# A change to a kernel

A Trainium2 kernel in Tile for eight cores. Each change is traced through the code before it is run; then its result is given, and at the end why.

## The inputs

From the reference program:

~~~python
D_MODEL = 1024
BATCH = 1
SEQ = 256
DEPTH = 2
N_RET_HEADS = 4
RET_QK_DIM = D_MODEL // N_RET_HEADS
RET_V_DIM = 2 * RET_QK_DIM
RET_QK_TOTAL = N_RET_HEADS * RET_QK_DIM
RET_V_TOTAL = N_RET_HEADS * RET_V_DIM
RET_IN_WIDTH = 2 * RET_QK_TOTAL + 2 * RET_V_TOTAL
RET_CHUNK = 128
ROPE_BASE = 10000.0
POOL_WINDOWS = (2, 4, 8, 16)
POOL_GROUPS = len(POOL_WINDOWS)
POOL_GROUP_WIDTH = D_MODEL // POOL_GROUPS
D_FF = ((8 * D_MODEL // 3 + 255) // 256) * 256
N_EXPERTS = 8
TOP_K = 2
D_FF_EXPERT = 7 * D_MODEL // 2
MOE_BLOCK = 256
N_MOD = 6
EPS = 1e-6
N_A = (DEPTH + 1) // 2
N_B = DEPTH // 2
kernel_name = 'hybrid_retention_pool_moe_adaln'
_drawn_inputs = setup_float32
def setup_float32(seed: int = 0) -> dict:
    key = jax.random.key(0)
    ks = jax.random.split(key, 24)
    f32 = jnp.float32
    nrm = lambda k, shape, s: jax.random.normal(k, shape, f32) * s
    D = D_MODEL
    return {
        'x': nrm(ks[0], (BATCH, SEQ, D), 1.0),
        'c': nrm(ks[1], (BATCH, D), 1.0),
        'ada_w': nrm(ks[2], (DEPTH, D, N_MOD * D), 0.5 * D ** -0.5),
        'ada_b': nrm(ks[3], (DEPTH, N_MOD * D), 0.01),
        'norm_gain': 1.0 + nrm(ks[4], (DEPTH, 2, D), 0.05),
        'ret_w_in': nrm(ks[5], (N_A, D, RET_IN_WIDTH), D ** -0.5),
        'ret_gn_gain': 1.0 + nrm(ks[6], (N_A, RET_V_TOTAL), 0.05),
        'ret_w_out': nrm(ks[7], (N_A, RET_V_TOTAL, D), RET_V_TOTAL ** -0.5),
        'ffn_w_gate': nrm(ks[8], (N_A, D, D_FF), D ** -0.5),
        'ffn_w_up': nrm(ks[9], (N_A, D, D_FF), D ** -0.5),
        'ffn_w_down': nrm(ks[10], (N_A, D_FF, D), D_FF ** -0.5),
        'pool_w': nrm(ks[11], (N_B, POOL_GROUPS, POOL_GROUP_WIDTH, POOL_GROUP_WIDTH), POOL_GROUP_WIDTH ** -0.5),
        'pool_b': nrm(ks[12], (N_B, POOL_GROUPS, POOL_GROUP_WIDTH), 0.01),
        'pool_scale': 1.0 + nrm(ks[13], (N_B, D), 0.1),
        'moe_router': nrm(ks[14], (N_B, D, N_EXPERTS), D ** -0.5),
        'moe_w_gate': nrm(ks[15], (N_B, N_EXPERTS, D, D_FF_EXPERT), D ** -0.5),
        'moe_w_up': nrm(ks[16], (N_B, N_EXPERTS, D, D_FF_EXPERT), D ** -0.5),
        'moe_w_down': nrm(ks[17], (N_B, N_EXPERTS, D_FF_EXPERT, D), D_FF_EXPERT ** -0.5),
        'final_norm_gain': 1.0 + nrm(ks[18], (D,), 0.05),
    }
def setup_float32(seed=0):
    import zlib
    import numpy as np
    out = dict(_drawn_inputs(seed))
    spreads = {}
    factors = {'ada_b': 3.062, 'ret_gn_gain': 5.315, 'pool_b': 23.048, 'pool_scale': 2.676}
    for name, (base, spread) in spreads.items():
        noise = np.random.default_rng([zlib.crc32(name.encode()), seed]).standard_normal(out[name].shape)
        drawn = base * np.exp(spread * noise) if base else spread * noise
        out[name] = __import__('jax').numpy.asarray(drawn.astype(out[name].dtype))
    for name, factor in factors.items():
        out[name] = (out[name] * factor).astype(out[name].dtype)
    return out
def setup_inputs():
    return {k: jnp.asarray(v).astype(jnp.bfloat16) for k, v in setup_float32(0).items()}
~~~

## The kernel

This version passes the check below. Parts that the changes do not touch are left out, as marked.

~~~python
import numpy as np
import ml_dtypes
import concourse.bass as bass
from concourse import mybir
A8 = ("core_a", "core_b", "hbm")
BF = mybir.dt.bfloat16
F32 = mybir.dt.float32
ALU = mybir.AluOpType
ACT = mybir.ActivationFunctionType
AX = mybir.AxisListType
G8 = [list(range(8))]
EPS = 1e-6
def input_shard_spec():
    return {
        "ret_gn_gain": (None, A8),
        "ret_w_out": (None, A8, None),
        "ffn_w_gate": (None, None, A8),
        "ffn_w_up": (None, None, A8),
        "ffn_w_down": (None, A8, None),
        "pool_w": (None, ("core_a", "core_b"), None, "hbm"),
        "pool_b": (None, ("core_a", "core_b"), "hbm"),
        "pool_scale": (None, A8),
# ... lines 23 to 27 left out
def _consts():
# ... lines 29 to 33 left out
    ident = np.eye(128)
    lstrict = np.triu(np.ones((128, 128)), 1)
    iota = np.tile(np.arange(128)[None, :], (128, 1))
    zsel = np.zeros((128, 240))
# ... lines 38 to 43 left out
    x3w = np.zeros((128, 2, 192))
# ... lines 45 to 57 left out
        lg = np.log1p(-(2.0 ** (-5.0 - h)))
# ... lines 59 to 69 left out
    return dict(a=f(shared_a), b=f(shared_b), c=f(shared_c), dec=f(dec), band=f(band),
                oh=np.ascontiguousarray(oh.astype(np.float32)))
def kernel(tc, ins, outs):
    E = mybir.EngineType
    with tc.manual_schedule(engines={E.PE, E.Activation, E.DVE, E.Pool, E.SP}):
        _kernel(tc, ins, outs)
def _kernel(tc, ins, outs):
    nc = tc.nc
    E = mybir.EngineType
    C = _consts()
    T = {k: nc.inline_tensor(v, name="cst_" + k) for k, v in C.items()}
    SYNC = mybir.DependencyInfo(mybir.DependencyClass.Sync, mybir.DependencyReason.DATA)
    with (tc.sbuf_pool(name="main", bufs=1) as P, tc.sbuf_pool(name="wts", bufs=18) as W,
          tc.psum_pool(name="ps", bufs=7) as PS):
        def blk():
            return W.tile([128, 4096], BF, tag="w8", name="w8")
        def bank(dtype=F32):
            return PS.tile([128, 512 if dtype == F32 else 1024], dtype, tag="b", name="bk")
        def mm(out, l, r, start, stop):
            nc.tensor.matmul(out, lhsT=l, rhs=r, start=start, stop=stop)
        def tl(shape, dt, name, tag=None, bufs=None):
            if tag is None:
                return P.tile(shape, dt, name=name)
            return P.tile(shape, dt, tag=tag, bufs=bufs, name=name)
        def t1(shape, dt, name):
            return tl(shape, dt, name, "t1", 10)
        def t2(shape, dt, name):
            return tl(shape, dt, name, "t2", 4)
        def th(shape, dt, name):
            return tl(shape, dt, name, "thb", 6)
        V, A, G = nc.vector, nc.scalar, nc.gpsimd
        c8 = tl([8, 128], BF, "c8")
        A.dma_start(out=c8[:], in_=ins["c"].rearrange("o (a f) -> (o a) f", a=8))
        ident = tl([128, 128], BF, "ident")
        A.dma_start(out=ident[:], in_=T["a"][:, :])
        rows = tl([128, 128], BF, "rows")
        G.dma_start(out=rows[0:96], in_=ins["ada_b"].rearrange("l (m f) -> (l m) f", f=128))
        G.dma_start(out=rows[96:128], in_=ins["norm_gain"].rearrange("l j (s f) -> (l j s) f", f=128))
        stream = []
        lim = [4 * 256]
        def sload(out, in_):
            i = nc.sync.dma_start(out=out, in_=in_)
            kb = 2 * int(np.prod(out.shape)) // 1024
            stream.append((i, kb))
            tot = 0
            for n in range(len(stream) - 1, -1, -1):
                tot += stream[n][1]
                if tot > lim[0] and n < len(stream) - 1:
                    tc.add_manual_dep(i.ins, stream[n][0].ins.name, SYNC, reason="stream depth")
                    break
            return i
        def part_(t, o, n, **kw):
            v = t[:, o:o + n]
            return v.rearrange("p (a f) -> p a f", **kw) if kw else v
        def kload(dst, src, pieces):
            n = dst.shape[1]
            st = n // pieces
            for i in range(pieces):
                sload(dst[:, i * st:(i + 1) * st], src[:, i * st:(i + 1) * st])
        adv = [ins["ada_w"][l].rearrange("(kc p) f -> p kc f", p=128) for l in range(2)]
        BX = blk()
# ... lines 131 to 154 left out
        BB = blk()
# ... lines 156 to 162 left out
        BC, BD = blk(), blk()
# ... lines 164 to 185 left out
        lstrict, iota = cc_[:, 0:128], cc_[:, 128:256]
        zsel, qsum = cc_[:, 256:496], cc_[:, 880:1008]
        x3w = cc_[:, 496:880].rearrange("p (h f) -> p h f", h=2)
        qsf = tl([128, 128], F32, "qsf")
        WG = ins["moe_w_gate"][0, 0].rearrange("(kc p) f -> p kc f", p=128)
        WU = ins["moe_w_up"][0, 0].rearrange("(kc p) f -> p kc f", p=128)
        WD = ins["moe_w_down"][0, 0].rearrange("(b p) f -> p b f", p=128)
        NG = 7
        moe_w = []
        def load_moe(g):
            tg, tu, td = (part_(blk(), 0, 4096, a=a) for a in (8, 8, 4))
            if g < 2:
                kload(tg, WG[:, :, g * 512:g * 512 + 512], 8)
                kload(tu, WU[:, :, g * 512:g * 512 + 512], 8)
                for b in range(4):
                    for h in range(2):
                        sload(td[:, b, h * 512:h * 512 + 512], WD[:, g * 4 + b, h * 512:h * 512 + 512])
            else:
                kload(tg, WG[:, :, g * 512:g * 512 + 512], 4)
                kload(tu, WU[:, :, g * 512:g * 512 + 512], 4)
                kload(td, WD[:, g * 4:g * 4 + 4, :], 4)
            moe_w.append((tg, tu, td))
# ... lines 208 to 210 left out
        G.dma_start(out=rows2[0:2], in_=ins["ret_gn_gain"].rearrange("o (b f) -> (o b) f", b=2))
        G.dma_start(out=rows2[2:3], in_=ins["pool_b"].rearrange("o g f -> (o g) f"))
        G.dma_start(out=rows2[3:4], in_=ins["pool_scale"][:, :])
        zz = tl([128, 512], BF, "zz")
        V.memset(zz[:], 0.0)
        ones = tl([128, 128], BF, "ones")
# ... lines 217 to 224 left out
        wm = PS.tile([128, 512], F32, tag="wm", bufs=1, name="wm")
        def warm(n):
            for _ in range(n):
                mm(wm[:], zz[:, 0:128], zz[:], True, True)
        def table(f):
            A.activation(dmy[:], epst[:], f)
        def exchange(items, sems=1):
            outs_ = [it[0] for it in items]
            with tc.collective(replica_groups=G8, shared_outs=outs_, sems=sems) as cc:
                tot = [0] * sems
                dst = [[] for _ in range(sems)]
                for it in items:
                    d, s_, kind, pat = it[:4]
                    k = it[4] if len(it) > 4 else 0
                    tot[k] += cc.remote_dma_broadcast_einops(d, s_, remote_sem=cc.sems[k], **{kind: pat})
                    dst[k].append(d)
                for k in range(sems):
                    cc.wait_inc(cc.sems[k], tot[k], acquire=dst[k])
# ... lines 243 to 250 left out
        V.tensor_copy(out=ccol[:], in_=tp[:, 0:8])
# ... lines 252 to 254 left out
        V.tensor_copy(out=cols[:, 0:128], in_=tp2[:, 0:128])
        warm(3)
        mods = tl([128, 12, 8], F32, "mods")
        modf = mods[:].rearrange("p m s -> p (m s)")
        own = tl([128, 12], F32, "own")
        def mod_mm(ws, name):
            pm = bank()
            i = 0
            for w in ws:
                for b in range(w.shape[2] // 128):
                    for kc in range(8):
                        mm(pm[:, i:i + 1], w[:, kc, b * 128:b * 128 + 128], ccol[:, kc:kc + 1], kc == 0, kc == 7)
                    i += 1
            t = tl([128, i], F32, name)
            V.tensor_copy(out=t[:], in_=pm[:, 0:i])
            r = tl([128, 8, i], F32, name + "r")
            return t, r
        def mod_finish(r, c0, n):
            V.tensor_add(out=modf[:, c0:c0 + 8 * n], in0=r[:].rearrange("p r j -> p (r j)"), in1=cols[:, c0:c0 + 8 * n])
            m0, m1 = c0 // 8, c0 // 8 + n
            V.tensor_copy(out=own[:, m0:m1], in_=mods[:, m0:m1, bass.ds(pidv, 1)].rearrange("p m o -> p (m o)"))
        def acol(l, m, gi, name):
            a = tl([128, 8], F32, name)
            V.scalar_tensor_tensor(out=a[:], in0=mods[:, l * 6 + m], scalar=1.0,
                                   in1=cols[:, 96 + gi * 8:104 + gi * 8], op0=ALU.add, op1=ALU.mult)
            return a
        def pick(a, name):
            o = tl([128, 1], F32, name)
            V.tensor_copy(out=o[:], in_=a[:, bass.ds(pidv, 1)])
            return o
# ... lines 285 to 288 left out
        V.scalar_tensor_tensor(out=sqx[:, 0, 512:1024], in0=xf[:, 0, 512:1024], scalar=1.0, in1=xf[:, 0, 512:1024], op0=ALU.mult, op1=ALU.mult,
                               accum_out=ssh[:, 0:1])
        A.activation(sqx[:, 1, 0:512], xf[:, 1, 0:512], ACT.Square, accum_out=ssq[:, 1:2])
        V.scalar_tensor_tensor(out=sqx[:, 1, 512:1024], in0=xf[:, 1, 512:1024], scalar=1.0, in1=xf[:, 1, 512:1024], op0=ALU.mult, op1=ALU.mult,
                               accum_out=ssh[:, 1:2])
        V.tensor_add(out=ssq[:], in0=ssq[:], in1=ssh[:])
# ... lines 295 to 299 left out
        V.reciprocal(out=rsx[:], in_=sdx[:])
# ... lines 301 to 310 left out
        for kc in range(8):
            src = tps[kc % 4][:, (kc // 4) * 256:(kc // 4) * 256 + 256]
            if kc % 2 == 0:
                V.tensor_scalar(out=hn[:, kc], in0=src, scalar1=a1[:, kc:kc + 1], scalar2=modf[:, kc:kc + 1], op0=ALU.mult, op1=ALU.add)
            else:
                A.activation(hn[:, kc], src, ACT.Identity, scale=a1[:, kc:kc + 1], bias=modf[:, kc:kc + 1])
        table(ACT.Silu)
        bq, bk_, bv0, bv1 = bank(), bank(), bank(), bank()
        qk = t2([128, 2, 2, 256], BF, "qk")
        m1 = t2([128, 2, 2, 256], BF, "m1")
        m2 = t2([128, 2, 2, 256], BF, "m2")
        rq = t2([128, 2, 2, 256], BF, "rq")
        for z, (bb, w) in enumerate(((bq, wq), (bk_, wk))):
            for b in range(2):
                for kc in range(8):
                    mm(bb[:, b * 256:b * 256 + 256], w[:, kc, b * 128:b * 128 + 128], hn[:, kc, :], kc == 0, kc == 7)
            A.copy(out=qk[:, z].rearrange("p a f -> p (a f)"), in_=bb[:])
            V.tensor_mul(out=m1[:, z], in0=qk[:, z], in1=cs[:, 0:2])
            V.tensor_mul(out=m2[:, z], in0=qk[:, z], in1=cs[:, 2:4])
            V.tensor_sub(out=rq[:, z, 0], in0=m1[:, z, 0], in1=m2[:, z, 1])
            V.tensor_add(out=rq[:, z, 1], in0=m2[:, z, 0], in1=m1[:, z, 1])
        vs = t1([128, 2, 256], BF, "vs")
        sg = t1([128, 2, 256], BF, "sg")
        pt = tl([128, 384], BF, "pt")
        for c, bb in enumerate((bv0, bv1)):
            for kc in range(8):
                mm(bb[:], hn[:, kc, c * 128:c * 128 + 128], wvg[:, kc, :], kc == 0, kc == 7)
            V.tensor_copy(out=vs[:, c], in_=bb[:, 0:256])
            A.activation(sg[:, c], bb[:, 256:512], ACT.Silu)
            if c == 0:
                bs = bank()
# ... lines 342 to 347 left out
        bo = [bank(), bank()]
        mm(bo[0][:, 0:256], pt[:, 0:128], vs[:, 0, :], True, True)
        mm(bo[1][:, 0:256], pt[:, 128:256], vs[:, 0, :], True, False)
        mm(bo[1][:, 0:256], pt[:, 256:384], vs[:, 1, :], False, True)
        gst = tl([128, 4], F32, "gst")
        osq = t1([128, 2, 256], BF, "osq")
        for c in range(2):
            V.tensor_reduce(out=gst[:, c:c + 1], in_=bo[c][:, 0:256], axis=AX.X, op=ALU.add)
        for c in range(2):
            A.activation(osq[:, c], bo[c][:, 0:256], ACT.Square, accum_out=gst[:, 2 + c:3 + c])
        table(ACT.Sqrt)
        gsr = tl([128, 8, 4], F32, "gsr")
        mB, mBr = mod_mm([aB], "mB")
        exchange([(gsr[:], gst[:], "repeat", "R p f -> S p R f"),
                  (mBr[:], mB[:], "repeat", "R p f -> S p R f", 1)], sems=2)
        tpx = bank(BF)
        nc.tensor.transpose(tpx[:, 0:4], rows2[:], ident[0:4, 0:4])
        V.tensor_copy(out=cols[:, 128:132], in_=tpx[:, 0:4])
        tp3 = bank(BF)
        for c in range(2):
            nc.tensor.transpose(tp3[:, c * 128:c * 128 + 128], xin[:, c, :], ident[:])
        x0 = tl([128, 256], F32, "x0", "x", 3)
        V.tensor_copy(out=x0[:], in_=tp3[:, 0:256])
        warm(9)
        gsu = tl([128, 4], F32, "gsu")
        V.tensor_add(out=gsu[:], in0=gsr[:, bass.ds(slot0, 1), :].rearrange("p o f -> p (o f)"),
                     in1=gsr[:, bass.ds(slot0 + 1, 1), :].rearrange("p o f -> p (o f)"))
        gm2 = tl([128, 2], F32, "gm2")
        V.scalar_tensor_tensor(out=gm2[:], in0=gsu[:, 0:2], scalar=1.0 / 512 / 512, in1=gsu[:, 0:2], op0=ALU.mult, op1=ALU.mult)
        gva = tl([128, 2], F32, "gva")
        V.scalar_tensor_tensor(out=gva[:], in0=gsu[:, 2:4], scalar=1.0 / 512, in1=gm2[:], op0=ALU.mult, op1=ALU.subtract)
        V.tensor_scalar(out=gva[:], in0=gva[:], scalar1=0.0, scalar2=None, op0=ALU.max)
        gsd = tl([128, 2], F32, "gsd")
        A.activation(gsd[:], gva[:], ACT.Sqrt, bias=epst[:])
        grs = tl([128, 2], F32, "grs")
        V.reciprocal(out=grs[:], in_=gsd[:])
        gnb = tl([128, 2], F32, "gnb")
        V.scalar_tensor_tensor(out=gnb[:], in0=gsu[:, 0:2], scalar=-1.0 / 512, in1=grs[:], op0=ALU.mult, op1=ALU.mult)
        on = t1([128, 2, 256], BF, "on")
        yt = t1([128, 2, 256], BF, "yt")
        y = t1([128, 2, 256], BF, "y")
        A.activation(on[:, 1], bo[1][:, 0:256], ACT.Identity, scale=grs[:, 1:2], bias=gnb[:, 1:2])
        V.tensor_scalar(out=on[:, 0], in0=bo[0][:, 0:256], scalar1=grs[:, 0:1], scalar2=gnb[:, 0:1], op0=ALU.mult, op1=ALU.add)
        by_ = [bank(BF), bank(BF)]
        for c in range(2):
            V.tensor_mul(out=yt[:, c], in0=on[:, c], in1=sg[:, c])
            for b in range(2):
                nc.tensor.transpose(by_[b][:, c * 128:c * 128 + 128], yt[:, c, b * 128:b * 128 + 128], ident[:])
        V.tensor_scalar(out=y[:, 0], in0=by_[0][:, 0:256], scalar1=cols[:, 128:129], scalar2=None, op0=ALU.mult)
        A.activation(y[:, 1], by_[1][:, 0:256], ACT.Copy, scale=cols[:, 129:130])
        mod_finish(mBr, 16, 4)
        a2 = acol(0, 4, 1, "a2")
        a2o = pick(a2, "a2o")
        x0a = t1([128, 256], F32, "x0a")
        V.tensor_scalar(out=x0a[:], in0=x0[:], scalar1=a2o[:], scalar2=None, op0=ALU.mult)
        ga2 = tl([128, 1], F32, "ga2")
        V.tensor_mul(out=ga2[:], in0=own[:, 2:3], in1=a2o[:])
        ub1 = tl([128, 258], BF, "ub1")
        V.tensor_copy(out=ub1[:, 256:258], in_=own[:, 3:4].broadcast_to([128, 2]))
        def proj_rs(chunks, tag, extra=[], sems=1, mid=None):
            part = tl([128, 8, 256], BF, "pa" + tag, "part", 1)
            rec = tl([128, 8, 256], BF, "re" + tag, "rec", 1)
            n = len(chunks)
            def seg(bb, b, i0, i1):
                for i in range(i0, i1):
                    mm(bb[:, 0:256], chunks[i][0][:, b * 128:b * 128 + 128], chunks[i][1], i == 0, i == n - 1)
# ... lines 414 to 417 left out
            for b in range(8):
                bb = pre[b] if b in pre else bank()
                seg(bb, b, n - 1 if b in pre else 0, n)
                if b % 2 == 0:
                    V.tensor_copy(out=part[:, b], in_=bb[:, 0:256])
                else:
                    A.copy(out=part[:, b], in_=bb[:, 0:256])
            exchange([(rec[:], part[:], "rearrange", "R p S f -> S p R f")] + extra, sems=sems)
            if mid:
                mid()
            bb = bank()
            for r in range(8):
                mm(bb[:, 0:256], ident[:], rec[:, r, :], r == 0, r == 7)
            return bb
        FB = ((0, 128), (128, 128), (256, 96))
        mm1 = {}
        def mid_o():
            mm1["t"] = mod_mm([aC, aD], "mC")
            warm(3)
        bb = proj_rs([(wo[:, 0], y[:, 0]), (wo[:, 1], y[:, 1])], "o", mid=mid_o)
        mC, mCr = mm1["t"]
        def residual_send(bb, g, ga, xo, xa, ub, w, tag, extra=[]):
            xn = tl([128, 256], F32, "x" + tag, "x", 3)
            V.scalar_tensor_tensor(out=xn[:], in0=bb[:, 0:256], scalar=g, in1=xo[:], op0=ALU.mult, op1=ALU.add)
            V.scalar_tensor_tensor(out=ub[:, 0:256], in0=bb[:, 0:256], scalar=ga, in1=xa[:], op0=ALU.mult, op1=ALU.add)
            sq = th([128, 256], BF, "sq" + tag)
            A.activation(sq[:], xn[:], ACT.Square)
            ps = bank()
            for c in range(2):
                mm(ps[:, c:c + 1], sq[:, c * 128:c * 128 + 128], ones[:, 0:1], True, True)
            ss = tl([128, 2], F32, "ss" + tag)
            V.tensor_copy(out=ss[:], in_=ps[:, 0:2])
            ur = tl([128, 8, w], BF, "ur" + tag, "ur", 1)
            sr = tl([128, 8, 2], F32, "sr" + tag)
            exchange([(ur[:], ub[:], "repeat", "R p f -> S p R f"),
                      (sr[:], ss[:], "repeat", "R p f -> S p R f", 1)] + extra, sems=2 + len(extra))
            return xn, ur, sr
        def rstd_cols(sr, tag):
            sm = tl([128, 2], F32, "sm" + tag)
            V.tensor_reduce(out=sm[:], in_=sr[:].rearrange("p r f -> p f r"), axis=AX.X, op=ALU.add)
            sd = tl([128, 2], F32, "sd" + tag)
            A.activation(sd[:], sm[:], ACT.Sqrt, bias=epst[:], scale=1.0 / 1024)
            rs = tl([128, 2], F32, "rs" + tag)
            V.reciprocal(out=rs[:], in_=sd[:])
            return rs
        def row_bc(cols_, n, out, eng):
            bb = bank()
            for i in range(n):
                dg = th([128, 128], BF, "dg")
                V.tensor_scalar(out=dg[:], in0=ident[:], scalar1=cols_[:, i:i + 1], scalar2=None, op0=ALU.mult)
                mm(bb[:, i * 128:i * 128 + 128], ones[:], dg[:], True, True)
            eng(out=out, in_=bb[:, 0:n * 128])
        st3 = {}
        stt = tl([128, 26], F32, "stt")
        def mid_f1():
# ... lines 473 to 475 left out
            a3o, a4o = pick(a3, "a3o"), pick(a4, "a4o")
            xa = t1([128, 256], F32, "x1a")
            V.tensor_scalar(out=xa[:], in0=x1_[0][:], scalar1=a3o[:], scalar2=None, op0=ALU.mult)
            ga = tl([128, 1], F32, "ga3")
# ... lines 480 to 488 left out
            identf = tl([128, 128], F32, "identf")
            V.tensor_copy(out=identf[:], in_=ident[:])
            st3.update(a4o=a4o, xa=xa, ga=ga, gb=gb, gs=gs, rwf=rwf, rws=rws, identf=identf)
        x1_ = []
# ... lines 493 to 496 left out
        rs2 = rstd_cols(sr, "n2")
        rsb = t1([128, 256], F32, "rsb")
        act = tl([128, 3, 256], BF, "fact")
        fb = tl([128, 3, 2], F32, "fb")
        for b, (f0, fn) in enumerate(FB):
            bgt, but = bank(), bank()
            for kc in range(8):
                mm(bgt[0:fn, 0:257], fg[:, kc, f0:f0 + fn], ur[:, kc, 0:257], kc == 0, kc == 7)
            if b == 0:
                row_bc(rs2, 2, rsb[:], A.copy)
                table(ACT.Silu)
            V.tensor_copy(out=fb[0:fn, b, 0:1], in_=bgt[0:fn, 256:257])
            tg_ = t1([128, 256], F32, "tg_")
            V.tensor_mul(out=tg_[0:fn], in0=bgt[0:fn, 0:256], in1=rsb[0:fn])
            sl_ = t1([128, 256], F32, "sl_")
            A.activation(sl_[0:fn], tg_[0:fn], ACT.Silu, bias=fb[0:fn, b, 0:1])
            if b == 0:
                mid_f1()
            for kc in range(8):
                mm(but[0:fn, 0:257], fu[:, kc, f0:f0 + fn], ur[:, kc, 0:257], kc == 0, kc == 7)
            V.tensor_copy(out=fb[0:fn, b, 1:2], in_=but[0:fn, 256:257])
            tu_ = t1([128, 256], F32, "tu_")
            V.tensor_mul(out=tu_[0:fn], in0=but[0:fn, 0:256], in1=rsb[0:fn])
            V.scalar_tensor_tensor(out=act[0:fn, b], in0=tu_[0:fn], scalar=fb[0:fn, b, 1:2], in1=sl_[0:fn], op0=ALU.add, op1=ALU.mult)
        table(ACT.Sqrt)
        warm(1)
        def mid_f():
            warm(6)
            a4o, gs, rws = st3["a4o"], st3["gs"], st3["rws"]
            shb = th([128, 128], F32, "shb") if False else tl([128, 128], F32, "shb")
            V.tensor_copy(out=shb[:], in_=own[:, 9:10].broadcast_to([128, 128]))
            a4r = tl([128, 128], F32, "a4r")
            row_bc(a4o, 1, a4r[:], A.copy)
            gsr_ = tl([128, 128], F32, "gsr_")
            row_bc(gs, 1, gsr_[:], A.copy)
            for c in range(2):
                V.tensor_mul(out=pw[:, c], in0=pw[:, c], in1=gsr_[:])
            bsh = bank()
            mm(bsh[:, 0:8], shb[:], rws[:], True, True)
            V.tensor_copy(out=stt[:, 18:26], in_=bsh[:, 0:8])
            st3.update(a4r=a4r)
        bb = proj_rs([(fd[:, 0], act[:, 0]), (fd[:, 1], act[:, 1]), (fd[0:96, 2], act[0:96, 2])], "f", mid=mid_f)
        ub2 = tl([128, 256], BF, "ub2")
        x2, ur, sr = residual_send(bb, own[:, 5:6], st3["ga"][:], x1, st3["xa"], ub2, 256, "2")
        x2b = t1([128, 256], F32, "x2b")
        V.tensor_scalar(out=x2b[:], in0=x2[:], scalar1=st3["gb"][:], scalar2=None, op0=ALU.add)
        bxt = bank()
        for c in range(2):
            mm(bxt[:, c * 128:c * 128 + 128], x2b[:, c * 128:c * 128 + 128], st3["identf"][:], True, True)
        x2t = t1([128, 256], F32, "x2t")
        A.copy(out=x2t[:], in_=bxt[:, 0:256])
        warm(2)
        bz = [bank(), bank()]
        for c in range(2):
            for kc in range(2):
                mm(bz[c][:, 0:128], ur[:, bass.ds(slotp + kc, 1), c * 128:c * 128 + 128].rearrange("p o f -> p (o f)"),
                   pw[:, kc, :], kc == 0, kc == 1)
        rs3 = rstd_cols(sr, "n3")
        zt = th([128, 256], BF, "zt")
        V.tensor_scalar(out=zt[:, 0:128], in0=bz[0][:, 0:128], scalar1=rs3[:, 0:1], scalar2=None, op0=ALU.mult)
        A.activation(zt[:, 128:256], bz[1][:, 0:128], ACT.Copy, scale=rs3[:, 1:2])
        bf_ = bank()
        mm(bf_[:, 0:128], zt[:, 0:128], band[:, 0, 0:128], True, True)
        mm(bf_[:, 128:256], zt[:, 0:128], band[:, 0, 128:256], True, False)
        mm(bf_[:, 128:256], zt[:, 128:256], band[:, 1, 128:256], False, True)
        bt_ = bank()
        mm(bt_[:, 0:128], band[:, 0, 0:128], zt[:, 0:128], True, True)
        mm(bt_[:, 128:256], band[:, 0, 128:256], zt[:, 0:128], True, False)
        mm(bt_[:, 128:256], band[:, 1, 128:256], zt[:, 128:256], False, True)
        x3 = tl([128, 256], F32, "x3", "x", 3)
        V.tensor_add(out=x3[:], in0=bf_[:, 0:256], in1=x2b[:])
        x3t = t1([128, 2, 128], F32, "x3t")
        V.tensor_add(out=x3t[:].rearrange("p c f -> p (c f)"), in0=bt_[:, 0:256], in1=x2t[:])
        sq4 = th([128, 2, 128], BF, "sq4")
        for c in range(2):
            A.activation(sq4[:, c], x3t[:, c], ACT.Square, accum_out=stt[:, 16 + c:17 + c])
        bl = bank()
        for c in range(2):
            mm(bl[:, c * 8:c * 8 + 8], x3[:, c * 128:c * 128 + 128], st3["rwf"][:], True, True)
        utx = t1([128, 4, 128], BF, "utx")
        for c in range(2):
            V.tensor_mul(out=utx[:, c], in0=x3t[:, c], in1=st3["a4r"][:])
        V.tensor_copy(out=stt[:, 0:16], in_=bl[:, 0:16])
        V.tensor_copy(out=utx[:, 2:4], in_=x3t[:])
        str_ = tl([128, 8, 26], F32, "str_")
        h4 = tl([128, 8, 2, 128], BF, "h4", "hn", 1)
        xr = tl([128, 2, 128], BF, "xr")
        exchange([(str_[:], stt[:], "repeat", "R p f -> S p R f", 0),
                  (h4[:], utx[:, 0:2], "repeat", "R p c f -> S p R c f", 1)]
                 + [(xr[:, c], utx[:, 2 + c], "rearrange", "R (S a) f -> S (R a) f", 2) for c in range(2)], sems=3)
        lim[0] = 5 * 256
        for g in range(2, 6):
            load_moe(g)
        g2bc = tl([128, 1024], F32, "g2bc", "ur", 1)
        for hh in range(2):
            row_bc(mods[:, 11, hh * 4:hh * 4 + 4], 4, g2bc[:, hh * 512:hh * 512 + 512], A.copy)
        warm(3)
        sm = tl([128, 26], F32, "sm4")
        V.tensor_reduce(out=sm[:], in_=str_[:].rearrange("p r f -> p f r"), axis=AX.X, op=ALU.add)
        sd4 = tl([128, 2], F32, "sd4")
        A.activation(sd4[:], sm[:, 16:18], ACT.Sqrt, bias=epst[:], scale=1.0 / 1024)
        table(ACT.Silu)
        rs4 = tl([128, 2], F32, "rs4")
        V.reciprocal(out=rs4[:], in_=sd4[:])
        lg = tl([128, 2, 8], F32, "lg")
        mx = tl([128, 2, 8], F32, "mx")
        for c in range(2):
            V.scalar_tensor_tensor(out=lg[:, c], in0=sm[:, c * 8:c * 8 + 8], scalar=rs4[:, c:c + 1], in1=sm[:, 18:26],
                                   op0=ALU.mult, op1=ALU.add)
        for c in range(2):
            V.max(out=mx[:, c], in_=lg[:, c])
        le = lg[:, :, bass.ds(pidv, 1)].rearrange("p c o -> p (c o)")
        maskb = tl([128, 2], BF, "maskb")
        V.tensor_tensor(out=maskb[:], in0=le, in1=mx[:, :, 1], op=ALU.is_ge)
        bp_ = bank()
        mm(bp_[:, 0:1], lstrict, maskb[:, 0:1], True, True)
        mm(bp_[:, 1:2], lstrict, maskb[:, 1:2], True, False)
        mm(bp_[:, 1:2], ones[:], maskb[:, 0:1], False, True)
        posm = tl([128, 2], F32, "posm")
        big = tl([128, 2], F32, "big")
        V.tensor_scalar(out=big[:], in0=maskb[:], scalar1=-1000.0, scalar2=1000.0, op0=ALU.mult, op1=ALU.add)
        V.tensor_add(out=posm[:], in0=bp_[:, 0:2], in1=big[:])
        Gr = th([128, 2, 128], BF, "Gr")
        for c in range(2):
            V.tensor_scalar(out=Gr[:, c], in0=iota, scalar1=posm[:, c:c + 1], scalar2=rs4[:, c:c + 1],
                            op0=ALU.is_equal, op1=ALU.mult)
        warm(4)
        bh = [bank() for _ in range(4)]
        he = tl([128, 8, 128], BF, "he", "he", 1)
        for r in range(8):
            src = bh[r // 2][:, (r % 2) * 128:(r % 2) * 128 + 128]
            for c in range(2):
                mm(src, h4[:, r, c, :], Gr[:, c], c == 0, c == 1)
        for r in (0, 2, 1, 3, 4, 6, 5, 7):
            src = bh[r // 2][:, (r % 2) * 128:(r % 2) * 128 + 128]
            if (r // 2) % 2 == 0:
                V.tensor_scalar(out=he[:, r], in0=src, scalar1=mods[:, 9, r:r + 1], scalar2=None, op0=ALU.add)
            else:
                A.activation(he[:, r], src, ACT.Identity, bias=mods[:, 9, r:r + 1])
        mall = tl([128, 2, 8], BF, "mall")
        for c in range(2):
            V.tensor_scalar(out=mall[:, c], in0=lg[:, c], scalar1=mx[:, c, 1:2], scalar2=None, op0=ALU.is_ge)
        bcn = bank()
        mm(bcn[0:1, 0:16], ones[:, 0:1], mall[:].rearrange("p c e -> p (c e)"), True, True)
        cnt8 = tl([1, 16], F32, "cnt8")
        V.tensor_copy(out=cnt8[:], in_=bcn[0:1, 0:16])
        cnts = tl([1, 8], F32, "cnts")
        V.tensor_add(out=cnts[:], in0=cnt8[:, 0:8], in1=cnt8[:, 8:16])
        cnt = tl([1, 1], mybir.dt.int32, "cnt")
        V.tensor_reduce(out=cnt[:], in_=cnts[:], axis=AX.X, op=ALU.max)
        df = tl([128, 2], F32, "df")
        V.tensor_sub(out=df[:], in0=mx[:, :, 0], in1=mx[:, :, 1])
        tnh = tl([128, 2], F32, "tnh")
        A.activation(tnh[:], df[:], ACT.Tanh, scale=0.5)
        ist = tl([128, 2], F32, "ist")
        V.tensor_tensor(out=ist[:], in0=le, in1=mx[:, :, 0], op=ALU.is_ge)
        V.tensor_scalar(out=ist[:], in0=ist[:], scalar1=1.0, scalar2=-0.5, op0=ALU.mult, op1=ALU.add)
        gt = tl([128, 2], F32, "gt")
        V.tensor_mul(out=gt[:], in0=ist[:], in1=tnh[:])
        V.tensor_scalar(out=gt[:], in0=gt[:], scalar1=0.5, scalar2=None, op0=ALU.add)
        Gg = th([128, 2, 128], BF, "Gg")
        for c in range(2):
            V.tensor_scalar(out=Gg[:, c], in0=iota, scalar1=posm[:, c:c + 1], scalar2=gt[:, c:c + 1],
                            op0=ALU.is_equal, op1=ALU.mult)
        def overflow():
            xs = t1([128, 256], F32, "xs")
            A.copy(out=xs[:], in_=bx[:, 0:256])
            pos2 = tl([128, 2], F32, "pos2")
            V.tensor_scalar(out=pos2[:], in0=posm[:], scalar1=-float(128), scalar2=None, op0=ALU.add)
            G2 = th([128, 2, 128], BF, "G2")
            for c in range(2):
                V.tensor_scalar(out=G2[:, c], in0=iota, scalar1=pos2[:, c:c + 1], scalar2=rs4[:, c:c + 1],
                                op0=ALU.is_equal, op1=ALU.mult)
            he2 = tl([128, 8, 128], BF, "he2", "he", 1)
            for r in range(8):
                bb = bank()
                for c in range(2):
                    mm(bb[:, 0:128], h4[:, r, c, :], G2[:, c], c == 0, c == 1)
                V.tensor_scalar(out=he2[:, r], in0=bb[:, 0:128], scalar1=mods[:, 9, r:r + 1], scalar2=None, op0=ALU.add)
            G2g = th([128, 2, 128], BF, "G2g")
            bb = bank(BF)
            for c in range(2):
                V.tensor_scalar(out=G2g[:, c], in0=iota, scalar1=pos2[:, c:c + 1], scalar2=gt[:, c:c + 1],
                                op0=ALU.is_equal, op1=ALU.mult)
                nc.tensor.transpose(bb[:, c * 128:c * 128 + 128], G2g[:, c], ident[:])
            GT2 = tl([128, 2, 128], BF, "GT2")
            V.tensor_copy(out=GT2[:].rearrange("p c f -> p (c f)"), in_=bb[:, 0:256])
            o0, o1 = bank(), bank()
            for g in range(NG):
                tg, tu, td = (part_(blk(), 0, 4096, a=a) for a in (8, 8, 4))
                G.dma_start(out=tg, in_=WG[:, :, g * 512:g * 512 + 512])
                G.dma_start(out=tu, in_=WU[:, :, g * 512:g * 512 + 512])
                G.dma_start(out=td, in_=WD[:, g * 4:g * 4 + 4, :])
                bgt, but = bank(), bank()
                for bb, w in ((bgt, tg), (but, tu)):
                    for b in range(4):
                        for kc in range(8):
                            mm(bb[:, b * 128:b * 128 + 128], w[:, kc, b * 128:b * 128 + 128], he2[:, kc], kc == 0, kc == 7)
                sl = t2([128, 512], F32, "sl2")
                A.activation(sl[:], bgt[:], ACT.Silu)
                ac = tl([128, 512], BF, "ac2", "ac", 3)
                V.tensor_mul(out=ac[:], in0=sl[:], in1=but[:])
                for b in range(4):
                    mm(o0[:], ac[:, b * 128:b * 128 + 128], td[:, b, 0:512], g == 0 and b == 0, g == NG - 1 and b == 3)
                    mm(o1[:], ac[:, b * 128:b * 128 + 128], td[:, b, 512:1024], g == 0 and b == 0, g == NG - 1 and b == 3)
            ys2 = t2([128, 1024], BF, "ys2")
            g2r = tl([128, 512], F32, "g2r", "part", 1)
            for hh, oo in enumerate((o0, o1)):
                row_bc(mods[:, 11, hh * 4:hh * 4 + 4], 4, g2r[:], A.copy)
                V.tensor_mul(out=ys2[:, hh * 512:hh * 512 + 512], in0=oo[:], in1=g2r[:])
            part2 = tl([128, 2, 1024], BF, "part2", "part", 1)
            rec2 = tl([128, 2, 1024], BF, "rec2", "rec", 1)
            for hh in range(2):
                for c in range(2):
                    bb = bank()
                    mm(bb[:], GT2[:, c], ys2[:, hh * 512:hh * 512 + 512], True, True)
                    A.copy(out=part2[:, c, hh * 512:hh * 512 + 512], in_=bb[:])
            exchange([(rec2[:, c], part2[:, c], "rearrange", "R (S a) f -> S (R a) f") for c in range(2)])
            bb = bank()
            for q in range(4):
                for c in range(2):
                    o = 112 - (c * 64 + q)
                    mm(bb[:, 0:256], zsel[:, o:o + 128], rec2[:, c, q * 256:q * 256 + 256], q == 0 and c == 0, c == 1 and q == 3)
            V.tensor_add(out=xs[:], in0=xs[:], in1=bb[:, 0:256])
            final_norm(xs[:])
        by0, by1 = bank(), bank()
        acs = []
        GT = tl([128, 2, 128], BF, "GT")
        fgb = t1([128, 256], BF, "fgb")
        def down(g):
            ac, td = acs[g], moe_w[g][2]
            for b in range(4):
                st_, sp_ = (g == 0 and b == 0), (g == NG - 1 and b == 3)
                mm(by0[:], ac[:, b * 128:b * 128 + 128], td[:, b, 0:512], st_, sp_)
                mm(by1[:], ac[:, b * 128:b * 128 + 128], td[:, b, 512:1024], st_, sp_)
        for g in range(NG):
            tg, tu, td = moe_w[g]
            bgt, but = bank(), bank()
            for bb, w in ((bgt, tg), (but, tu)):
                for b in range(4):
                    for kc in range(8):
                        mm(bb[:, b * 128:b * 128 + 128], w[:, kc, b * 128:b * 128 + 128], he[:, kc], kc == 0, kc == 7)
            sl = t2([128, 512], F32, "sl")
            A.activation(sl[:], bgt[:], ACT.Silu)
            ac = tl([128, 512], BF, "ac", "ac", 3)
            V.tensor_mul(out=ac[:], in0=sl[:], in1=but[:])
            acs.append(ac)
            if g > 0:
                down(g - 1)
            if g == 0:
                load_moe(6)
            if g == 1:
                cntv = nc.values_load(cnt[0:1, 0:1], engines=[E.PE, E.Activation, E.DVE, E.Pool], min_val=0, max_val=256)
            if g == 1:
                btg = bank(BF)
                for c in range(2):
                    nc.tensor.transpose(btg[:, c * 128:c * 128 + 128], Gg[:, c], ident[:])
                V.tensor_copy(out=GT[:].rearrange("p c f -> p (c f)"), in_=btg[:, 0:256])
            if g == 2:
                V.tensor_copy(out=qsf[:], in_=qsum)
                G.dma_start(out=fgb[:], in_=ins["final_norm_gain"].rearrange("(o q f) -> o q f", o=1, q=4).broadcast_to([32, 4, 256]))
        ac, td = acs[NG - 1], moe_w[NG - 1][2]
        ys = t2([128, 1024], BF, "ys")
        for hh, byh in enumerate((by0, by1)):
            for b in range(4):
                mm(byh[:], ac[:, b * 128:b * 128 + 128], td[:, b, hh * 512:hh * 512 + 512], False, b == 3)
            V.tensor_mul(out=ys[:, hh * 512:hh * 512 + 512], in0=byh[:], in1=g2bc[:, hh * 512:hh * 512 + 512])
        table(ACT.Sqrt)
        bx = bank()
        mm(bx[:, 0:256], zz[:, 0:128], zz[:, 0:256], True, False)
        for c in range(2):
            for hf in range(2):
                o = 64 - c * 64
                mm(bx[:, hf * 128:hf * 128 + 128], x3w[:, hf, o:o + 128], xr[:, c, :], False, False)
        part = tl([128, 2, 1024], BF, "partm", "part", 1)
        rec = tl([128, 2, 1024], BF, "recm", "rec", 1)
        srec = []
        for hh in range(2):
            for c in range(2):
                srec.append((rec[:, c, hh * 512:hh * 512 + 512], part[:, c, hh * 512:hh * 512 + 512], "rearrange", "R (S a) f -> S (R a) f", hh))
                bb = bank()
                mm(bb[:], GT[:, c], ys[:, hh * 512:hh * 512 + 512], True, True)
                if c == 0:
                    A.copy(out=part[:, c, hh * 512:hh * 512 + 512], in_=bb[:])
                else:
                    V.tensor_copy(out=part[:, c, hh * 512:hh * 512 + 512], in_=bb[:])
        exchange(srec, sems=2)
        warm(4)
        for q in range(4):
            for c in range(2):
                o = 112 - (c * 64 + q)
                mm(bx[:, 0:256], zsel[:, o:o + 128], rec[:, c, q * 256:q * 256 + 256], False, c == 1 and q == 3)
        fr = tl([128, 8, 256], BF, "fr", "ur", 1)
        def final_norm(xsrc_):
            fsq = t1([128, 256], F32, "fsq")
            fss = tl([128, 1], F32, "fss", "fss", 1)
            A.activation(fsq[:], xsrc_, ACT.Square, accum_out=fss[:])
            bf2 = bank()
            mm(bf2[:, 0:1], qsf[:], fss[:], True, True)
            fsd = tl([128, 1], F32, "fsd", "fsd", 1)
            A.activation(fsd[:], bf2[:, 0:1], ACT.Sqrt, bias=epst[:], scale=1.0 / 1024)
            frs = tl([128, 1], F32, "frs", "frs", 1)
            V.reciprocal(out=frs[:], in_=fsd[:])
            fo = th([128, 256], BF, "fo")
            V.scalar_tensor_tensor(out=fo[:], in0=xsrc_, scalar=frs[:], in1=fgb[:], op0=ALU.mult, op1=ALU.mult)
            exchange([(fr[:], fo[:], "repeat", "R p f -> S p R f")])
        final_norm(bx[:, 0:256])
        with tc.If(cntv > 128, preferred_fallthrough_block=False):
            overflow()
        ov = outs[0][0].rearrange("(c r a) (q f) -> c (a q) r f", c=2, r=8, q=4)
        for c in range(2):
            eng = nc.sync if c == 0 else nc.scalar
            eng.dma_start(out=ov[c], in_=fr[c * 64:c * 64 + 64])
~~~

## The check

Each version is built for the chip and then run in the instruction-level simulator with its race detector on. The run must end, and the outputs must be finite and agree with the reference within bounds. A version can fail by a data race, a semaphore race, a deadlock, NaN or inf, wrong values, a read of memory that it has not written, or a refusal by the build. The simulator fills memory that was never written with NaN and refuses most reads of bytes that still belong to an earlier tile. Tile gives a tile its slot at its first write; tiles of one tag take their slots in the order in which the code first writes them, while other ready work may be reordered; a deadlock over slots is found when the kernel is built. The race detector takes semaphore waits and drains, with what follows from them, as order. Queue order serves between TensorE's matmuls and transposes, except in the row-tile case below; on another engine it does not order a compute instruction's write after an earlier compute instruction's read, whatever the distance. It also counts as data races, when nothing orders them, two engines on one PSUM bank and 32-partition quadrant, reads included; two matmuls from different row tiles of one tiling mode into one bank and quadrant; and two Pool instructions in which different Q7 cores both read or both write the same 16 partitions, the cores being counted from each operand's start partition. A wait on an engine's compute instruction covers its earlier compute instructions. Most reads of SBUF or PSUM bytes last written under another tensor's name are refused, padding included.

## Change 1, to the kernel above

~~~diff
--- before.py
+++ after.py
@@ -612,6 +612,8 @@
         mm(bp_[:, 0:1], lstrict, maskb[:, 0:1], True, True)
         mm(bp_[:, 1:2], lstrict, maskb[:, 1:2], True, False)
         mm(bp_[:, 1:2], ones[:], maskb[:, 0:1], False, True)
+        mm(bp_[0:1, 2:3], ones[:, 0:1], maskb[:, 0:1], True, False)
+        mm(bp_[0:1, 2:3], ones[:, 0:1], maskb[:, 1:2], False, True)
         posm = tl([128, 2], F32, "posm")
         big = tl([128, 2], F32, "big")
         V.tensor_scalar(out=big[:], in0=maskb[:], scalar1=-1000.0, scalar2=1000.0, op0=ALU.mult, op1=ALU.add)
@@ -633,17 +635,11 @@
                 V.tensor_scalar(out=he[:, r], in0=src, scalar1=mods[:, 9, r:r + 1], scalar2=None, op0=ALU.add)
             else:
                 A.activation(he[:, r], src, ACT.Identity, bias=mods[:, 9, r:r + 1])
-        mall = tl([128, 2, 8], BF, "mall")
-        for c in range(2):
-            V.tensor_scalar(out=mall[:, c], in0=lg[:, c], scalar1=mx[:, c, 1:2], scalar2=None, op0=ALU.is_ge)
-        bcn = bank()
-        mm(bcn[0:1, 0:16], ones[:, 0:1], mall[:].rearrange("p c e -> p (c e)"), True, True)
-        cnt8 = tl([1, 16], F32, "cnt8")
-        V.tensor_copy(out=cnt8[:], in_=bcn[0:1, 0:16])
-        cnts = tl([1, 8], F32, "cnts")
-        V.tensor_add(out=cnts[:], in0=cnt8[:, 0:8], in1=cnt8[:, 8:16])
+        own_n = tl([1, 2], F32, "own_n")
+        V.tensor_scalar(out=own_n[:, 0:1], in0=bp_[0:1, 2:3], scalar1=128.5, scalar2=None, op0=ALU.is_ge)
+        V.tensor_scalar(out=own_n[:, 1:2], in0=bp_[0:1, 2:3], scalar1=192.5, scalar2=None, op0=ALU.is_ge)
         cnt = tl([1, 1], mybir.dt.int32, "cnt")
-        V.tensor_reduce(out=cnt[:], in_=cnts[:], axis=AX.X, op=ALU.max)
+        V.tensor_add(out=cnt[:], in0=own_n[:, 0:1], in1=own_n[:, 1:2])
         df = tl([128, 2], F32, "df")
         V.tensor_sub(out=df[:], in0=mx[:, :, 0], in1=mx[:, :, 1])
         tnh = tl([128, 2], F32, "tnh")
@@ -658,67 +654,69 @@
         for c in range(2):
             V.tensor_scalar(out=Gg[:, c], in0=iota, scalar1=posm[:, c:c + 1], scalar2=gt[:, c:c + 1],
                             op0=ALU.is_equal, op1=ALU.mult)
-        def overflow():
-            xs = t1([128, 256], F32, "xs")
-            A.copy(out=xs[:], in_=bx[:, 0:256])
-            pos2 = tl([128, 2], F32, "pos2")
+        def overflow(C2):
+            pos2 = tl([128, 2], F32, "pos2", "pos2", 1)
             V.tensor_scalar(out=pos2[:], in0=posm[:], scalar1=-float(128), scalar2=None, op0=ALU.add)
             G2 = th([128, 2, 128], BF, "G2")
             for c in range(2):
-                V.tensor_scalar(out=G2[:, c], in0=iota, scalar1=pos2[:, c:c + 1], scalar2=rs4[:, c:c + 1],
+                V.tensor_scalar(out=G2[:, c, 0:C2], in0=iota[:, 0:C2], scalar1=pos2[:, c:c + 1], scalar2=rs4[:, c:c + 1],
                                 op0=ALU.is_equal, op1=ALU.mult)
             he2 = tl([128, 8, 128], BF, "he2", "he", 1)
             for r in range(8):
                 bb = bank()
                 for c in range(2):
-                    mm(bb[:, 0:128], h4[:, r, c, :], G2[:, c], c == 0, c == 1)
-                V.tensor_scalar(out=he2[:, r], in0=bb[:, 0:128], scalar1=mods[:, 9, r:r + 1], scalar2=None, op0=ALU.add)
+                    mm(bb[:, 0:C2], h4[:, r, c, :], G2[:, c, 0:C2], c == 0, c == 1)
+                if r % 2:
+                    V.tensor_scalar(out=he2[:, r, 0:C2], in0=bb[:, 0:C2], scalar1=mods[:, 9, r:r + 1], scalar2=None, op0=ALU.add)
+                else:
+                    A.activation(he2[:, r, 0:C2], bb[:, 0:C2], ACT.Identity, bias=mods[:, 9, r:r + 1])
             G2g = th([128, 2, 128], BF, "G2g")
+            GT2 = th([128, 2, 128], BF, "GT2")
             bb = bank(BF)
             for c in range(2):
-                V.tensor_scalar(out=G2g[:, c], in0=iota, scalar1=pos2[:, c:c + 1], scalar2=gt[:, c:c + 1],
+                V.tensor_scalar(out=G2g[:, c, 0:C2], in0=iota[:, 0:C2], scalar1=pos2[:, c:c + 1], scalar2=gt[:, c:c + 1],
                                 op0=ALU.is_equal, op1=ALU.mult)
-                nc.tensor.transpose(bb[:, c * 128:c * 128 + 128], G2g[:, c], ident[:])
-            GT2 = tl([128, 2, 128], BF, "GT2")
-            V.tensor_copy(out=GT2[:].rearrange("p c f -> p (c f)"), in_=bb[:, 0:256])
+                nc.tensor.transpose(bb[0:C2, c * 128:c * 128 + 128], G2g[:, c, 0:C2], ident[:])
+            V.tensor_copy(out=GT2[0:C2].rearrange("p c f -> p (c f)"), in_=bb[0:C2, 0:256])
+            order = [1, 2, 3, 4, 5, 6, 0]
+            ov_w = dict(enumerate(moe_w))
+            ov_a = {}
             o0, o1 = bank(), bank()
-            for g in range(NG):
-                tg, tu, td = (part_(blk(), 0, 4096, a=a) for a in (8, 8, 4))
-                G.dma_start(out=tg, in_=WG[:, :, g * 512:g * 512 + 512])
-                G.dma_start(out=tu, in_=WU[:, :, g * 512:g * 512 + 512])
-                G.dma_start(out=td, in_=WD[:, g * 4:g * 4 + 4, :])
+            def down2(n):
+                ac_, td_ = ov_a[order[n]], ov_w[order[n]][2]
+                for b in range(4):
+                    st_, sp_ = (n == 0 and b == 0), (n == NG - 1 and b == 3)
+                    mm(o0[0:C2], ac_[:, b * C2:b * C2 + C2], td_[:, b, 0:512], st_, sp_)
+                    mm(o1[0:C2], ac_[:, b * C2:b * C2 + C2], td_[:, b, 512:1024], st_, sp_)
+            for n, g in enumerate(order):
+                tg, tu, td = ov_w[g]
                 bgt, but = bank(), bank()
                 for bb, w in ((bgt, tg), (but, tu)):
                     for b in range(4):
                         for kc in range(8):
-                            mm(bb[:, b * 128:b * 128 + 128], w[:, kc, b * 128:b * 128 + 128], he2[:, kc], kc == 0, kc == 7)
+                            mm(bb[:, b * C2:b * C2 + C2], w[:, kc, b * 128:b * 128 + 128], he2[:, kc, 0:C2], kc == 0, kc == 7)
                 sl = t2([128, 512], F32, "sl2")
-                A.activation(sl[:], bgt[:], ACT.Silu)
+                A.activation(sl[:, 0:4 * C2], bgt[:, 0:4 * C2], ACT.Silu)
                 ac = tl([128, 512], BF, "ac2", "ac", 3)
-                V.tensor_mul(out=ac[:], in0=sl[:], in1=but[:])
-                for b in range(4):
-                    mm(o0[:], ac[:, b * 128:b * 128 + 128], td[:, b, 0:512], g == 0 and b == 0, g == NG - 1 and b == 3)
-                    mm(o1[:], ac[:, b * 128:b * 128 + 128], td[:, b, 512:1024], g == 0 and b == 0, g == NG - 1 and b == 3)
+                V.tensor_mul(out=ac[:, 0:4 * C2], in0=sl[:, 0:4 * C2], in1=but[:, 0:4 * C2])
+                ov_a[g] = ac
+                if n > 0:
+                    down2(n - 1)
+                if n == 1:
+                    tg, tu, td = moe_w[1]
+                    G.dma_start(out=tg, in_=WG[:, :, 0:512])
+                    G.dma_start(out=tu, in_=WU[:, :, 0:512])
+                    G.dma_start(out=td, in_=WD[:, 0:4, :])
+                    ov_w[0] = (tg, tu, td)
+            down2(NG - 1)
             ys2 = t2([128, 1024], BF, "ys2")
-            g2r = tl([128, 512], F32, "g2r", "part", 1)
             for hh, oo in enumerate((o0, o1)):
-                row_bc(mods[:, 11, hh * 4:hh * 4 + 4], 4, g2r[:], A.copy)
-                V.tensor_mul(out=ys2[:, hh * 512:hh * 512 + 512], in0=oo[:], in1=g2r[:])
-            part2 = tl([128, 2, 1024], BF, "part2", "part", 1)
-            rec2 = tl([128, 2, 1024], BF, "rec2", "rec", 1)
+                V.tensor_mul(out=ys2[0:C2, hh * 512:hh * 512 + 512], in0=oo[0:C2], in1=g2bc[0:C2, hh * 512:hh * 512 + 512])
             for hh in range(2):
                 for c in range(2):
                     bb = bank()
-                    mm(bb[:], GT2[:, c], ys2[:, hh * 512:hh * 512 + 512], True, True)
-                    A.copy(out=part2[:, c, hh * 512:hh * 512 + 512], in_=bb[:])
-            exchange([(rec2[:, c], part2[:, c], "rearrange", "R (S a) f -> S (R a) f") for c in range(2)])
-            bb = bank()
-            for q in range(4):
-                for c in range(2):
-                    o = 112 - (c * 64 + q)
-                    mm(bb[:, 0:256], zsel[:, o:o + 128], rec2[:, c, q * 256:q * 256 + 256], q == 0 and c == 0, c == 1 and q == 3)
-            V.tensor_add(out=xs[:], in0=xs[:], in1=bb[:, 0:256])
-            final_norm(xs[:])
+                    mm(bb[:], GT2[0:C2, c], ys2[0:C2, hh * 512:hh * 512 + 512], True, True)
+                    V.tensor_add(out=part[:, c, hh * 512:hh * 512 + 512], in0=part[:, c, hh * 512:hh * 512 + 512], in1=bb[:])
         by0, by1 = bank(), bank()
         acs = []
         GT = tl([128, 2, 128], BF, "GT")
@@ -746,7 +744,10 @@
             if g == 0:
                 load_moe(6)
             if g == 1:
-                cntv = nc.values_load(cnt[0:1, 0:1], engines=[E.PE, E.Activation, E.DVE, E.Pool], min_val=0, max_val=256)
+                cntv = nc.values_load(cnt[0:1, 0:1], engines=[E.PE, E.Activation, E.DVE, E.Pool], min_val=0, max_val=2)
+                ovd = {e: cntv for e in (E.PE, E.Activation, E.DVE, E.Pool)}
+            if g == 4:
+                tc.switch_hint(ovd, 3, "ovf")
             if g == 1:
                 btg = bank(BF)
                 for c in range(2):
@@ -761,13 +762,6 @@
             for b in range(4):
                 mm(byh[:], ac[:, b * 128:b * 128 + 128], td[:, b, hh * 512:hh * 512 + 512], False, b == 3)
             V.tensor_mul(out=ys[:, hh * 512:hh * 512 + 512], in0=byh[:], in1=g2bc[:, hh * 512:hh * 512 + 512])
-        table(ACT.Sqrt)
-        bx = bank()
-        mm(bx[:, 0:256], zz[:, 0:128], zz[:, 0:256], True, False)
-        for c in range(2):
-            for hf in range(2):
-                o = 64 - c * 64
-                mm(bx[:, hf * 128:hf * 128 + 128], x3w[:, hf, o:o + 128], xr[:, c, :], False, False)
         part = tl([128, 2, 1024], BF, "partm", "part", 1)
         rec = tl([128, 2, 1024], BF, "recm", "rec", 1)
         srec = []
@@ -780,7 +774,17 @@
                     A.copy(out=part[:, c, hh * 512:hh * 512 + 512], in_=bb[:])
                 else:
                     V.tensor_copy(out=part[:, c, hh * 512:hh * 512 + 512], in_=bb[:])
+        for arm in tc.Switch(ovd, 3, "ovf"):
+            if arm:
+                overflow(64 * arm)
         exchange(srec, sems=2)
+        table(ACT.Sqrt)
+        bx = bank()
+        mm(bx[:, 0:256], zz[:, 0:128], zz[:, 0:256], True, False)
+        for c in range(2):
+            for hf in range(2):
+                o = 64 - c * 64
+                mm(bx[:, hf * 128:hf * 128 + 128], x3w[:, hf, o:o + 128], xr[:, c, :], False, False)
         warm(4)
         for q in range(4):
             for c in range(2):
@@ -801,8 +805,6 @@
             V.scalar_tensor_tensor(out=fo[:], in0=xsrc_, scalar=frs[:], in1=fgb[:], op0=ALU.mult, op1=ALU.mult)
             exchange([(fr[:], fo[:], "repeat", "R p f -> S p R f")])
         final_norm(bx[:, 0:256])
-        with tc.If(cntv > 128, preferred_fallthrough_block=False):
-            overflow()
         ov = outs[0][0].rearrange("(c r a) (q f) -> c (a q) r f", c=2, r=8, q=4)
         for c in range(2):
             eng = nc.sync if c == 0 else nc.scalar
~~~

### Trace

1. Hunks in order.
 - Two matmuls added into `bp_[0:1, 2:3]`.
 - `mall`, `bcn`, `cnt8`, `cnts` removed; `own_n` [1,2] added; `cnt` now made by `tensor_add`.
 - `overflow(C2)` rewritten: width 64 or 128, weights in order 1..6,0, result added into `part`, no exchange inside.
 - `values_load` bound 2, `ovd`, `switch_hint` at g == 4.
 - `table(ACT.Sqrt)` and the `bx` matmuls moved below `exchange(srec)`; the `tc.Switch` placed before that exchange.
 - The final `tc.If` removed.

2. Does the new group in bank `bp_` harm the older ones? Its first matmul has start True, which clears the bits of the whole 2 KiB bank on quadrant 0, as the Trainium skill's PSUM page says, but not the data. Columns 0 and 1 finished earlier: `mm(bp_[:, 1:2], ones[:], maskb[:, 0:1], False, True)` precedes it, and PE matmuls complete in order. The second new matmul finds column 2 set and adds. Columns 0:2 are read later as data only. Closed.

3. What is the count? `maskb` holds 1 where this core's expert is in the top two, so column 2 of partition 0 is the number of its tokens, 0..256, exact in fp32. Counts: 128 gives 0+0, 129 gives 1+0, 192 gives 1, 193 gives 2. Arm 1 covers positions 128..191 with 64 columns, arm 2 covers 128..255 with 128. No token is dropped, and `max_val=2` holds. `own_n` is fully written, by two VectorE instructions, before the add; Tile puts the wait between them. An int32 output from an fp32 VectorE computation is legal, and 0, 1, 2 are exact.

4. Does `bp_` living longer exhaust the 7 banks? It is now read after the `he` evacuation. Live then: `bp_` and four `bh`, five slots. The `bh` matmuls need no slot that `bp_` holds, so the VectorE reads after `he` are reached. The removed `bcn` even frees one.

5. The count is now local, so cores take different arms. Could that break a collective? The old block contained `exchange` and `final_norm`, and used the maximum over experts so that all cores agreed. The new body has neither; `exchange(srec, sems=2)` stands after the Switch on every core. A slower core merely sends later, and every receiver waits for the full total of `remote_dma_broadcast_einops`. No divergence of collectives.

6. Are the weights still there? `ov_w = dict(enumerate(moe_w))`, seven groups of three blocks against `bufs=18`. Groups 0..5 fill 18 slots; `load_moe(6)` at g == 0 takes three more, to be freed by group 0 after `down(0)`. Groups 1..6 then occupy all 18 up to the Switch. `ov_w[0]` names overwritten tiles, but it is replaced at n == 1 before use at n == 6. Groups 1..6 must not lose a slot: no `blk()` follows `load_moe(6)`, since the old overflow's `blk()` calls are gone.

7. Does any non-MoE block hold a slot at that time? If `cc_` sat in a W block, group 6 would need a group 1 slot, whose release now comes after the Switch, which itself needs group 6. The line that makes `cc_` is left out. The printed sizes, 6 blocks for groups 0 and 1 plus 12 for `range(2, 6)`, make exactly 18, which fits no other resident. An open remainder, not a finding.

8. The reload at n == 1: first trip n=0, g=1 reads `tg`, `tu` of moe_w[1]. Trip n=1, g=2 issues its matmuls, then `down2(0)` reads moe_w[1]'s `td`. Only then do three `G.dma_start` write those tiles, so Tile's WAR tracking makes Pool wait for PE. At n=6, g=0 the matmuls read the same tiles with a RAW wait; `down2(6)` takes `td` from `ov_w[0]`. Arm 2 builds its own dict, and only one arm runs, so group 1 is intact at its start. The sources `WG[:, :, 0:512]` and `WD[:, 0:4, :]` are group 0.

9. Shapes for C2 = 64: `G2[:, c, 0:64]` is written and read at the same width. `he2[:, r, 0:64]` is written for r = 0..7 (VectorE on odd r, ScalarE on even) and read as `he2[:, kc, 0:C2]`. `bgt` uses columns 0:256, each b-group closed before the next start. `sl` and `ac` use 0:256; `ac_[:, b * 64:b * 64 + 64]` reaches 256. `o0[0:64]` starts once, at n=0, b=0, and ends at n=6, b=3; no other start touches that bank. Nothing unwritten is read.

10. The transpose: input [128,64], identity [128,128], output `bb[0:64, c*128:...]` in a BF bank; the copy reads `bb[0:C2, 0:256]`. The unit-step pairs are aligned. `GT2[0:64]` by `ys2[0:64]` gives K=64, M=128, both starting at partition 0, each product in its own bank.

11. Slots inside an arm: `o0`, `o1` plus two pairs of `bgt`, `but` make six of seven banks; `by0`, `by1` are free after `ys`. Tag "ac" has 3 slots: `ac` of n−1 is read by `down2(n-1)` one trip later, two live. "t2" 4, "thb" 6 and "he" 1 (`he` finished in trip 6) suffice. `g2bc` on tag "ur" is read here; the next user `fr` is first written in `final_norm`, later. SBUF does not grow noticeably.

12. The sum: `part` is fully written by ScalarE (c == 0) and VectorE before the Switch; each add reads `part` in SBUF and `bb` in PSUM, one PSUM input, legal. The exchange reads `part` afterwards. Each `GT2` column is zero for tokens outside the overflow, so the sum equals the old second exchange, apart from bf16 rounding. Is `g2bc` the same factor as `g2r`? Both come from `row_bc(mods[:, 11, ...])`.

13. Engines: the arm uses PE, ScalarE, VectorE and Pool DMAs, exactly the four in `ovd`; SP has nothing inside. Moving `bx` later changes only bank use; `xr` and `x3w` are still live and `final_norm` reads `bx` after the last stop.

14. Weighing: no certain failure was found. The riskiest access is the overwriting of moe_w[1]; it is closed by `down2(n - 1)` preceding the DMAs at n == 1. What remains is the hidden home of `cc_` and the behaviour of `tc.Switch` over differing arms. The forecast is a pass.

Verdict before the run: it passes the check (chance of passing: 77 in 100).

### Result

The version passed the check.

## Why change 1 passed

A near version deadlocked:

~~~text
concourse.bass_interp.DeadlockException: Deadlock detected!
Tile w8_1957 (needed by I-1960, InstDMACopy from kernel.py::707) is waiting for a slot of tag 'w8' (without tag= or offset=, a tile's tag is its name) of pool 'wts' (bufs=18); all of that tag's slots are held by w8_1001, w8_1002, w8_1003, w8_1201, w8_1202, w8_1203, w8_214, w8_215, w8_216, w8_956, w8_957, w8_958, w8_971, w8_972, w8_973, w8_986, w8_987, w8_988.
If the tiles on a line above must be live at the same time, raise bufs= for their tag or give some of them another tag.
Core 0, ins I-1961, InstDMACopy from kernel.py::708 deadlocked waiting for instruction I-1960, InstDMACopy from kernel.py::707 to start in instruction I-1961
[cut]
~~~

From that version to this one:

~~~diff
--- before.py
+++ after.py
@@ -704,5 +704,5 @@
                     down2(n - 1)
                 if n == 1:
-                    tg, tu, td = (part_(blk(), 0, 4096, a=a) for a in (8, 8, 4))
+                    tg, tu, td = moe_w[1]
                     G.dma_start(out=tg, in_=WG[:, :, 0:512])
                     G.dma_start(out=tu, in_=WU[:, :, 0:512])
~~~

The riskiest place is the reload of group 0's weights inside the arm. Tag `w8` has `bufs=18`. Groups 0 to 5 fill it, and `load_moe(6)` needs three more slots, so one older group gives up its own. From then on six groups are resident and all are read in the arm through `ov_w`.

The near version took three new tiles there, `(part_(blk(), 0, 4096, a=a) for a in (8, 8, 4))`. Its message shows the result: `w8_1957`, needed by a DMA copy, waits for a slot of `w8`, and all 18 are held: six groups of three. Each of those groups is still read later, in this arm or in the other one: the second arm's `dict(enumerate(moe_w))` names group 1 again, so group 1's slots are likely not released while the first arm is being laid out. No slot can come free, and the build finds the cycle.

The passing version writes `tg, tu, td = moe_w[1]`. It overwrites tiles that already hold slots, so nothing is allocated. The data order is kept because group 1's gate and up matmuls ran at n == 0 and `down2(n - 1)` reads its `td` before the three `G.dma_start` lines in program order; Tile makes the DMAs wait for those reads.

On a chip. No chip run of this version is shown, and a pass in the simulator leaves that open.

The trace in hindsight. The forecast was right. Steps 6 and 8 decided it: 18 slots full at the Switch, no `blk()` afterwards, and group 1 overwritten only after `down2(0)`.

Step 7's count holds: `BX`, `BB`, `BC` and `BD` also come from `blk()`, but they are not among the residents at that point. Its doubt about the home of `cc_` rested on a left-out line; the near version's message settles it, since the 18 held slots are six runs of three consecutive tiles, as six calls of `load_moe` take them, and no other block is among them.

Step 11's "six of seven banks" is the peak inside the loop over `order`. The `bb` tiles share the tag, but they are evacuated ahead of that loop or first written after it.

Step 14's doubt over `tc.Switch` with different arms per core is settled for this simulator run.

To carry over. When a block inside a Switch arm reloads data, count the pool slots still held: a new tile needs a free slot, whereas writing into a tile already held needs its earlier reads and writes to be finished.
